# A change to a kernel

A Trainium2 kernel in Tile. Each change is traced through the code before it is run; then its result is given, and at the end why.

## The inputs

From the reference program:

~~~python
D_MODEL = 1024
BATCH = 1
SEQ = 2048
DEPTH = 1
DEC_BATCH = 1
DEC_SEQ = 256
PAST_LEN = 128
HEAD_DIM = 64
M_HEADS = 8
M_WIDTH = M_HEADS * HEAD_DIM
A_HEADS = 8
A_KV_HEADS = 2
A_WIDTH = A_HEADS * HEAD_DIM
KV_WIDTH = A_KV_HEADS * HEAD_DIM
MIX_WIDTH = M_WIDTH + A_WIDTH
N_GATES = 4 * M_HEADS
IN_COLS = 4 * M_WIDTH + N_GATES + A_WIDTH + 2 * KV_WIDTH
D_FF = 2816
CONV_W = 3
GRID_W = 64
CHUNK = 64
Q_BLOCK = 128
ROPE_THETA = 10000.0
EPS = 1e-6
kernel_name = "hybrid_mlstm_gqa_convffn_encoder"
_drawn_inputs = setup_inputs
def setup_inputs(seed: int = 0) -> dict:
    key = jax.random.key(seed)
    ks = jax.random.split(key, 20)
    nrm = jax.random.normal
    f32 = jnp.float32
    forget_bias = jnp.tile(jnp.linspace(3.0, 6.0, M_HEADS, dtype=f32), 2)
    b_gates = jnp.concatenate([
        0.1 * nrm(ks[0], (DEPTH, 2 * M_HEADS), f32),
        forget_bias[None] + 0.1 * nrm(ks[1], (DEPTH, 2 * M_HEADS), f32),
    ], axis=-1)
    conv_center = jnp.array([0.0, 1.0, 0.0], f32).reshape(1, 3, 1)
    return {
        "x_prompt": nrm(ks[2], (BATCH, SEQ, D_MODEL), f32),
        "x_sample": nrm(ks[3], (DEC_BATCH, DEC_SEQ, D_MODEL), f32),
        "w_in": nrm(ks[4], (DEPTH, D_MODEL, IN_COLS), f32) * D_MODEL ** -0.5,
        "b_gates": b_gates,
        "mh_norm_w": 1.0 + 0.05 * nrm(ks[5], (DEPTH, M_WIDTH), f32),
        "q_norm_w": 1.0 + 0.05 * nrm(ks[6], (DEPTH, HEAD_DIM), f32),
        "k_norm_w": 1.0 + 0.05 * nrm(ks[7], (DEPTH, HEAD_DIM), f32),
        "w_out": nrm(ks[8], (DEPTH, MIX_WIDTH, D_MODEL), f32) * MIX_WIDTH ** -0.5,
        "norm1_w": 1.0 + 0.05 * nrm(ks[9], (DEPTH, D_MODEL), f32),
        "norm2_w": 1.0 + 0.05 * nrm(ks[10], (DEPTH, D_MODEL), f32),
        "w_up": nrm(ks[11], (DEPTH, D_MODEL, 2 * D_FF), f32) * D_MODEL ** -0.5,
        "conv_w": conv_center + 0.3 * nrm(ks[12], (DEPTH, CONV_W, 2 * D_FF), f32),
        "conv_b": 0.01 * nrm(ks[13], (DEPTH, 2 * D_FF), f32),
        "w_down": nrm(ks[14], (DEPTH, D_FF, D_MODEL), f32) * D_FF ** -0.5,
        "final_norm_w": 1.0 + 0.05 * nrm(ks[15], (D_MODEL,), f32),
    }
def setup_inputs(seed=0):
    import zlib
    import numpy as np
    out = dict(_drawn_inputs(seed))
    spreads = {}
    factors = {'q_norm_w': 8.0, 'k_norm_w': 8.0, 'conv_b': 7.639, 'mh_norm_w': 3.215}
    for name, (base, spread) in spreads.items():
        noise = np.random.default_rng([zlib.crc32(name.encode()), seed]).standard_normal(out[name].shape)
        drawn = base * np.exp(spread * noise) if base else spread * noise
        out[name] = __import__('jax').numpy.asarray(drawn.astype(out[name].dtype))
    for name, factor in factors.items():
        out[name] = (out[name] * factor).astype(out[name].dtype)
    return out
~~~

## The kernel

This version passes the check below. Parts that the changes do not touch are left out, as marked.

~~~python
from contextlib import ExitStack, nullcontext
import numpy as np
import concourse.bass as bass
import concourse.tile as tile
from concourse import mybir
from concourse.masks import make_identity
F32 = mybir.dt.float32
F32R = mybir.dt.float32r
AF = mybir.ActivationFunctionType
ALU = mybir.AluOpType
AX = mybir.AxisListType
PSUM = bass.MemoryType.PSUM
DRAM = bass.MemoryType.DRAM
P = 128
D = 1024
NCC = D // P
T1, T2 = 2048, 256
T = T1 + T2
NT = T // P
NT1 = T1 // P
HD = 64
FF = 2816
NFC = FF // P
# ... lines 24 to 32 left out
BT = 256
NB = T // BT
# ... lines 35 to 48 left out
NP = NFC // 2
CG = 384
APRI = 1000
WB = 8
# ... lines 53 to 96 left out
def split(g, hi, lo, src, r, col=None):
    nc = g.nc
    nc.sync.dma_start(r, src)
    nc.scalar.activation(hi, r, AF.Copy, scale=1.0 if col is None else col)
    if col is None:
# ... lines 102 to 109 left out
def rstd_cols(g, sp, pp, sqs, n, ptag, name, bufs=1):
    nc = g.nc
    k = n // P
    ps = pp.tile([P, 512], F32, tag=ptag, name="rs_" + name, bufs=bufs)
    for t in range(k):
        for i, sq in enumerate(sqs):
            nc.tensor.matmul(ps[:, 504 + 2 * t:506 + 2 * t], sq[:, t * P:(t + 1) * P], g.ones, start=i == 0,
                             stop=i == len(sqs) - 1)
    r = sp.tile([P, 4], F32, tag="rcol", name="rcol_" + name)[:, 0:k]
    nc.vector.tensor_scalar(r, ps[:, 504:504 + 2 * k].rearrange("p (t o) -> p t o", o=2)[:, :, 0], EPS, None, ALU.add)
    nc.gpsimd.tensor_tensor(r, r, g.mhalf[:, 0:k], ALU.pow)
    return ps, r
# ... lines 122 to 125 left out
def rstd_bc(g, sp, pp, sqs, n, ptag, name, bufs=1):
    return rstd_rows(g, *rstd_cols(g, sp, pp, sqs, n, ptag, name, bufs), n)
def phase_a(g, tc, sw, st_x, after_x, after_mm, after_pj, wm):
    nc = g.nc
    with ExitStack() as st:
        sp = st.enter_context(tc.tile_pool(name="a_s", bufs=2, reuse_waits="tile"))
        cp = st.enter_context(tc.tile_pool(name="a_c", bufs=1, reuse_waits="tile"))
        pp = st.enter_context(tc.tile_pool(name="a_p", bufs=2, space=PSUM, reuse_waits="tile"))
# ... lines 134 to 139 left out
        pp.tile([P, 2, P], F32R, tag="pk", name="place_pk")
# ... lines 141 to 147 left out
        order = list(range(NT1, NT)) + list(range(NT1))
        first = [sw.tile([P, D], F32, tag="w", name=f"first{k}", bufs=WB) for k in range(8)]
        xw = [first[k].rearrange("p (c t) -> p c t", c=NCC) for k in range(NX0)]
        xs = {}
        def front_a(i):
            n = order.index(i)
# ... lines 154 to 163 left out
        def front_c(i):
            x = xs.pop(i)
# ... lines 166 to 171 left out
            ps = pp.tile([P, 2], F32, tag="rs", name=f"rs_a{i}", bufs=2)
# ... lines 173 to 176 left out
        def weights(cs):
            for c in cs:
                r = first[NX0 + c] if NX0 + c < 8 else sx.tile([P, D], F32, tag="x", name=f"ra{c}", bufs=3)
# ... lines 180 to 201 left out
        def mm(*tiles):
            pjs = [pj_.tile([P, 1024], F32, tag="pj", name=f"pj{i}", bufs=2) for i in tiles]
            cols = ((0, 512), (512, 800))
            if tiles[0] == order[0]:
# ... lines 206 to 212 left out
            for i in tiles:
                nTs.pop(i)
# ... lines 215 to 255 left out
        def gates(i0, n):
# ... lines 257 to 270 left out
            for i in range(i0, i0 + n):
# ... lines 272 to 276 left out
                pg = pp.tile([40, 2, P], F32, tag="pk", name=f"pg{i}")
# ... lines 278 to 280 left out
        def post2(i, kz):
            pk = pp.tile([P, 2, P], F32R, tag="pk", name=f"pk{i}")
# ... lines 283 to 287 left out
        front_a(order[0])
        front_b(order[0])
        weights(range(0, 3))
        front_a(order[1])
        front_c(order[0])
        weights(range(3, 6))
        front_b(order[1])
        front_a(order[2])
        weights(range(6, NCC))
        front_c(order[1])
        front_b(order[2])
        tables()
        front_c(order[2])
        tables2(slice(0, 2))
        front_a(order[3])
        prev = None
        steps = []
        for n, i in enumerate(order):
            pj, = mm(i)
            if n:
                post2(order[n - 1], prev)
# ... lines 309 to 312 left out
            with ExitStack() as behind:
                if n + 3 < NT:
                    behind.enter_context(tc.issue_after(front_b(order[n + 3]).ins))
                    front_c(order[n + 3])
# ... lines 317 to 319 left out
                prev = post_b(i, qk, r)
# ... lines 321 to 325 left out
                if wm:
                    wm.pop(0)()
            if n + 4 < NT:
                front_a(order[n + 4])
# ... lines 330 to 332 left out
            if n % 4 == 1:
                for _ in (steps.pop() if steps else ()):
# ... lines 335 to 337 left out
        for _ in steps[0]:
            pass
        post2(order[-1], prev)
def gate_math(g, tc):
# ... lines 342 to 349 left out
    with ExitStack() as st:
        sp = st.enter_context(tc.tile_pool(name="g_s", bufs=1, side="right", reuse_waits="tile"))
        pp = st.enter_context(tc.tile_pool(name="g_p", bufs=1, space=PSUM, side="right", reuse_waits="tile"))
# ... lines 353 to 361 left out
        end = (select("e_last", [[0, P]], -(P - 1), 1), select("e_first", [[0, P]], 0, -1))
# ... lines 363 to 365 left out
        pb = pp.tile([P, 2, NT, 8], F32, tag="pb", name="pb")
# ... lines 367 to 377 left out
        for i0 in range(0, NT, 6):
            pt = pp.tile([P, 6, 64], F32, tag="pt", name=f"gpt{i0}")
# ... lines 380 to 383 left out
        nm = sp.tile([P, 2, NT, 8], F32, name="nm")
        nc.vector.tensor_tensor(nm, b.rearrange("p n b h -> p b n h"), mt, ALU.subtract)
        pe = []
        for d in range(2):
            pe.append(pp.tile([P, 2, NT, 8], F32, tag="pb" if d else "pt", name=f"pe{d}"))
            for k, t in enumerate((mt, nm)):
                nc.tensor.matmul(pe[d][:, k].rearrange("p n h -> p (n h)"), end[d],
# ... lines 391 to 418 left out
        for i0 in range(0, NT, 4):
            n = min(4, NT - i0)
            pt = pp.tile([17, 4, P], F32, tag="pt", name=f"gnt{i0}")
# ... lines 422 to 426 left out
def attention(g, tc, s1, s2, pp):
    nc = g.nc
    sp = s1
# ... lines 430 to 440 left out
    def load_kv(grp, k0, k1, after=None):
# ... lines 442 to 444 left out
        sp = s2 if n == NT1 else s1
        kv[(grp, k0)] = parts = []
        for t0 in range(0, n, 4):
# ... lines 448 to 454 left out
            if after is not None:
# ... lines 456 to 482 left out
    def prep(n):
# ... lines 484 to 491 left out
        s.nm = "%d_%d" % s.qs[0][0:2]
        qz = qzs.pop(n)
        pq = pp.tile([P, 512], F32R, tag="sc", name="pq" + s.nm)
# ... lines 495 to 500 left out
        s.mx = sp.tile([P, 4, 4], F32, tag="mx", name="mx" + s.nm, bufs=2)
        s.nsp = -(-s.nk * P // 512)
        s.todo = [(t, z) for z in range(s.nsp) for t in range(s.nq)]
        return s
    def maxstep(s):
        t, z0 = s.todo.pop(0)
        w = min(512, s.nk * P - z0 * 512)
        ps = pp.tile([P, 512], F32, tag="sc", name=f"px{s.nm}_{t}_{z0}")
        nc.tensor.matmul(ps[:, 0:w], s.qq[:, t * P:(t + 1) * P], s.kv[z0][0][:, 0:w], start=True, stop=True)
        nc.vector.tensor_reduce(s.mx[:, t, z0:z0 + 1], ps[:, 0:w], AX.X, ALU.max)
    def prep2a(s):
        nq = s.nq
        s.m4 = sp.tile([P, 4], F32, tag="m4", name="m4" + s.nm, bufs=2)
        nc.vector.tensor_reduce(s.m4[:, 0:nq], s.mx[:, 0:nq, 0:s.nsp], AX.X, ALU.max)
        s.m4r = sp.tile([P, 4], F32R, tag="m4r", name="m4r" + s.nm, bufs=2)
        nc.vector.tensor_scalar(s.m4r[:, 0:nq], s.m4[:, 0:nq], -1.0, None, ALU.mult)
    def prep2b(s):
        pr = pp.tile([P, 512], F32, tag="sc", name="pr" + s.nm)
# ... lines 519 to 522 left out
    def scores(s, kp):
        N = s.N
        parts = []
        for z in range(2):
            ps = pp.tile([P, 512], F32, tag="sc", name=f"ps{s.nm}_{kp}_{z}")[:, 0:N]
# ... lines 528 to 538 left out
    def values(s, kp, parts):
        N = s.N
        if kp == 0:
            s.pv = pp.tile([P, 512], F32, tag="pv", name="pv" + s.nm, bufs=1)
        vs = [[v[:, (2 * kp + z) % 4, :] for v in s.kv[kp // 2][2]] for z in range(2)]
        todo = [(vs[z][k], parts[z][0]) for z in range(2) for k in range(2)] + [(vs[z][0], parts[z][1]) for z in range(2)]
        for k, (v, p) in enumerate(todo):
            nc.tensor.matmul(s.pv[0:HD if k in (1, 3) else P, 0:N], v, p, start=(kp == 0 and k == 0),
                             stop=(2 * kp + 2 == s.nk and k == 5))
    def fin1(s):
        N = s.N
        s.o1 = sp.tile([HD, 512], F32, tag="o1", name="o1" + s.nm, bufs=2)
        s.rs = sp.tile([HD, 512], F32, tag="rs", name="rs" + s.nm, bufs=1)
        nc.scalar.activation(s.o1[:, 0:N], s.pv[0:HD, 0:N], AF.Copy)
        nc.scalar.activation(s.rs[:, 0:N], s.pv[HD:P, 0:N], AF.Copy)
        s.left = list(range(0, N, P))
    def fin2(s):
        if s.left:
            r = s.rs[:, s.left[0]:s.left[0] + P]
            s.left.pop(0)
            nc.vector.reciprocal(r, r)
    def fin3(s):
        N = s.N
        nc.gpsimd.tensor_tensor(s.o1[:, 0:N], s.o1[:, 0:N], s.rs[:, 0:N], ALU.mult)
        for t0, (h, q0, q1) in part(s):
            r0 = HD * (h % 2)
            nc.gpsimd.dma_start(g.mix_d[q0 // 2:q1 // 2, r0:r0 + HD, 4 + h // 2].rearrange("n p t -> p n t"),
                                s.o1[:, t0 * P:(t0 + q1 - q0) * P].rearrange("p (n t) -> p n t", t=BT))
# ... lines 567 to 574 left out
    while cur.todo:
# ... lines 576 to 580 left out
    todo, fins = [], []
    def value():
        s, kp, parts = todo.pop(0)
        values(s, kp, parts)
        if kp == s.nk // 2 - 1:
            while fins:
                fins.pop(0)()
            fin1(s)
            fins.extend([lambda: fin2(s)] * 4 + [lambda: fin3(s), lambda: fin4(s)])
    for n in range(len(hbs)):
        nxt = prep(n + 1) if n + 1 < len(hbs) else None
# ... lines 592 to 594 left out
        for kp in range(nkp):
            todo.append((cur, kp, scores(cur, kp)))
# ... lines 597 to 600 left out
            if nxt is not None and nxt.todo:
                if n == len(hbs) // 2 - 1:
                    k = 2 * (kp - 2) - (nxt.nq * nxt.nsp - len(nxt.todo))
                else:
                    k = -(-len(nxt.todo) // max(nkp - kp - (MXZ if g.alone else MXE), 1))
                for i in range(k):
                    maxstep(nxt)
                    if i % 2:
                        yield 2 * A_MAX
                if not nxt.todo:
                    prep2a(nxt)
                    ready = nxt
            if len(todo) > PLAG:
                value()
                yield 0.6 * A_PAIR
            for _ in range(1 if kp < nkp - 1 else 2):
                if fins:
                    fins.pop(0)()
        if nxt is not None and nxt.todo:
            while nxt.todo:
                maxstep(nxt)
            prep2a(nxt)
            ready = nxt
# ... lines 624 to 626 left out
        cur = nxt
    while todo:
        yield A_PAIR
        value()
    while fins:
        fins.pop(0)()
def mlstm(g, tc, s1, sp, sw, sn, pj_, pm):
    nc = g.nc
    mhw = s1.tile([P, 4], F32, tag="mhw", name="mhw", bufs=1)
# ... lines 636 to 640 left out
    def weights(p):
# ... lines 642 to 651 left out
        for b in range(NB):
            s.kT.append(s1.tile([P, BT], F32, tag="kT", name=f"mkT{p}_{b}", bufs=NB))
            s.qb.append(s1.tile([P, 2, 2, P], F32, tag="qb", name=f"qb{p}_{b}", bufs=NB))
            s.va.append(s1.tile([P, 2, 2, 65], F32, tag="va", name=f"va{p}_{b}", bufs=NB))
# ... lines 656 to 661 left out
    def proj(s, b):
        nm = f"{s.p}_{b}"
# ... lines 664 to 666 left out
        pj = pj_.tile([P, 2, BT], F32, tag="mj", name="mj" + nm, bufs=MJ)
# ... lines 668 to 675 left out
        og = s1.tile([P, 2, P], F32, tag="og", name="og" + nm, bufs=1)
        pv = pj_.tile([P, 2, BT], F32, tag="mj", name="mv" + nm, bufs=MJ)
# ... lines 678 to 680 left out
        for o in range(2):
# ... lines 682 to 684 left out
            nc.scalar.activation(og[:, o], pv[:, o, P:BT], AF.Tanh, scale=g.rch[:, i:i + 1])
        nc.gpsimd.memset(s.va[b][:, :, :, 64:65], 1.0)
        nc.scalar.dma_start(g.og_d[s.p, b], og)
    def proj_halves(s, b, w0, name):
        nm = f"{s.p}_{b}"
# ... lines 690 to 692 left out
        pj = pj_.tile([P, 2, BT], F32, tag="mj", name=name + nm, bufs=MJ)
# ... lines 694 to 697 left out
    def proj_kv(s, b):
        pj = proj_halves(s, b, 0, "mj")
        nc.scalar.activation(s.kT[b], pj[:, 0], AF.Copy)
        s.vT = s1.tile([P, BT], F32, tag="og", name=f"vT{s.p}_{b}", bufs=1)
# ... lines 702 to 710 left out
    def proj_qo(s, b):
        og = s.og[b] = s1.tile([P, BT], F32, tag="ogT", name=f"ogT{s.p}_{b}", bufs=OTB)
# ... lines 713 to 723 left out
    def projT(s, b):
        nm = f"{s.p}_{b}"
# ... lines 726 to 728 left out
        kt = s1.tile([P, 2, P], F32, tag="kt", name="mkt" + nm, bufs=1)
        nc.scalar.activation(kt, pt, AF.Copy)
        for o in range(2):
            i = 2 * b + o
            kw = s.kw[i] = s1.tile([P, 2, 2, 64], F32, tag="kw", name=f"kw{s.p}_{i}", bufs=KWB)
# ... lines 734 to 736 left out
    def upd(s, i):
        nm = f"{s.p}_{i}"
        kw = s.kw.pop(i)
# ... lines 740 to 763 left out
    def out_m(s, i, o):
# ... lines 765 to 768 left out
        if s.p < LASTP:
            if i % 2 == 0:
                s.og = s1.tile([P, 2, P], F32, tag="ogT", name=f"ogr{s.p}_{i}", bufs=OTB)
# ... lines 772 to 778 left out
    def out_b(s, i, o):
        nm = f"{s.p}_{i}"
# ... lines 781 to 791 left out
        o.s1 = sp.tile([P, 2, 2, 65], F32, tag="s1", name="s1" + nm, bufs=S1B)
        nc.vector.tensor_tensor(o.s1, pI.rearrange("p h d e -> p d h e"),
                                tm[:, i, 2, :, s.hs].unsqueeze(3).to_broadcast([P, 2, 2, 65]), ALU.mult)
    def out_c(s, i, o):
        nm = f"{s.p}_{i}"
        s1 = o.s1
# ... lines 798 to 801 left out
        nc.vector.tensor_tensor(s1, pN, s1, ALU.add)
        dn = sp.tile([P, 2, 2], F32, tag="dn", name="dn" + nm, bufs=4)
        nc.vector.scalar_tensor_tensor(dn, s1[:, :, :, 64], -1.0, s1[:, :, :, 64], ALU.mult, ALU.max)
        nc.vector.tensor_tensor(dn, dn, tm[:, i, 3, :, s.hs], ALU.max)
        nc.vector.reciprocal(dn, dn)
        nc.vector.tensor_tensor(s1[:, :, :, 0:64], s1[:, :, :, 0:64],
                                dn.unsqueeze(3).to_broadcast([P, 2, 2, 64]), ALU.mult)
        hh = o.hh = sp.tile([P, 2, 64], F32, tag="hh", name="hh" + nm, bufs=DLAG)
        nc.vector.tensor_tensor(hh, s1[:, 0, :, 0:64], s1[:, 1, :, 0:64], ALU.add)
        ms = sp.tile([P, 2], F32, tag="mms", name="mms" + nm, bufs=4)
        for h in range(2):
            nc.scalar.activation(s1[:, 0, h, 0:64], hh[:, h, :], AF.Square, scale=0.125, accum_out=ms[:, h:h + 1])
# ... lines 814 to 820 left out
    def out_d(s, i, o):
        nm = f"{s.p}_{i}"
        pT = pm.tile([P, P], F32, tag="m", name="mT" + nm)
        nc.tensor.transpose(pT, o.hh.rearrange("p h d -> p (h d)"), g.ident)
        mx = sp.tile([P, P], F32, tag="mmx", name="mmx" + nm, bufs=2)
        if s.p < LASTP:
            nc.scalar.activation(mx, pT, AF.Copy, scale=mhw[:, s.p:s.p + 1])
        else:
            nc.vector.tensor_tensor(mx, pT, s.og[i // 2][:, (i % 2) * P:(i % 2) * P + P], ALU.mult)
        (nc.scalar if s.p < LASTP else nc.sync).dma_start(g.mix_d[i // 2, :, s.p, (i % 2) * P:(i % 2) * P + P], mx)
    def proj_steps(s):
        for b in range(NB + 2):
            if b < NB:
                (proj if s.p < LASTP else proj_kv)(s, b)
                if s.p == LASTP:
                    vback(s, b)
            if 2 <= b:
                with tc.high_priority(offset=MPRI):
                    upd(s, 2 * b - 4)
                    upd(s, 2 * b - 3)
            yield (6 if s.p < LASTP else 3) if b < NB else 0.5
            if 1 <= b <= NB:
                with tc.high_priority(offset=MPRI):
                    projT(s, b - 1)
            yield (6 if s.p < LASTP else 3) if b < NB else 0.5
    def out_steps(s):
        os_ = {}
        s.og = {}
        for i in range(NT + DLAG):
            if s.p == LASTP and i % 2 == 0 and i < NT:
                proj_qo(s, i // 2)
            if DLAG <= i:
                with tc.high_priority(offset=MPRI):
                    out_d(s, i - DLAG, os_.pop(i - DLAG))
            for lag, f in ((3, out_c), (2, out_b), (4, out_n), (1, out_a)):
                if lag <= i < NT + lag:
                    with tc.high_priority(offset=MPRI):
                        f(s, i - lag, os_[i - lag])
            if i == 0:
                os_[i] = out_l(s, i)
            if i + 1 < NT:
                with tc.issue_after(os_[i - DMB + 2].power) if i >= DMB - 2 else nullcontext():
                    os_[i + 1] = out_l(s, i + 1)
            if i < NT:
                with tc.issue_after(os_[i + 1].load.ins) if i + 1 < NT else nullcontext():
                    out_m(s, i, os_[i])
            yield (2.7 if s.p < LASTP else OW3) if i < NT else 1
    s = weights(0)
    yield from proj_steps(s)
    for p in range(4):
        with tc.high_priority(offset=MPRI):
            recur(s)
        outs = out_steps(s)
        if p < 3:
            s2 = weights(p + 1)
            ps = proj_steps(s2)
            for _ in range(4):
                yield next(outs)
            while True:
                a, b = next(outs, None), next(ps, None)
                if a is None and b is None:
                    break
                yield (a or 0) + (b or 0)
            s = s2
        else:
            yield from outs
def phase_c(g, sn, sp, pp, wps):
    nc = g.nc
    wo = ([], [])
    stage = []
    g.normed = set()
    def weights(k, c):
        w = wps[k].tile([P, 2, 512], F32R, tag="w", name=f"wo{c}_{k}", bufs=WB)
        wo[k].append(w)
        if k == 0:
            t = g.raw.tile([P, 512], F32, tag="raw", name=f"ro{c}_{k}", bufs=2)
        else:
            if c % 4 == 0:
                stage.append(sp.tile([P, 4, 512], F32, tag="x", name=f"ro{c}_{k}", bufs=2))
            t = stage[-1][:, c % 4]
# ... lines 901 to 907 stand in the diff
                if n and (n == 1 or n % 2 == 0):
                    m = sp.tile([P, 2, BT], F32R, tag="mx", name=f"cmx{b}_{c}", bufs=MXB)
                else:
                    m = sn.tile([P, 2, BT], F32R, tag="nT", name=f"cmx{b}_{c}", bufs=NTB)
                nc.sync.dma_start(f32(m[:, 1]), g.mix_d[b, :, c])
# ... lines 913 to 921 stand in the diff
            for c in range(NCC):
                for k, (a, h) in enumerate(((0, 0), (0, 1), (1, 0))):
                    nc.tensor.matmul(po[:, o], wo[z // 2][c][:, a, n], mx[c][:, h, :],
                                     start=(c == 0 and k == 0), stop=(c == NCC - 1 and k == 2))
                if c % 4 == 3:
                    yield
    def post(b, z, x, po, acc):
        xz = x[:, 2 * z:2 * z + 2]
        nc.vector.tensor_tensor(xz, po, xz, ALU.add)
        if z % 2:
            g.st.dma_start(g.x1_d[:, 2 * z - 2:2 * z + 2, b * BT:(b + 1) * BT], x[:, 2 * z - 2:2 * z + 2])
# ... lines 933 to 942 stand in the diff
            nc.vector.scalar_tensor_tensor(x[:, z], x[:, z], g.n2w[:, z:z + 1], r, ALU.mult, ALU.mult)
            if z % 4 == 3:
                if b * BT < N2A:
                    g.st.dma_start(g.n2_d[0][:, z - 3:z + 1, b * BT:(b + 1) * BT], x[:, z - 3:z + 1])
                if b * BT >= N2B:
                    g.st.dma_start(g.n2_d[1][:, z - 3:z + 1, b * BT - N2B:(b + 1) * BT - N2B], x[:, z - 3:z + 1])
        g.normed.add(b)
# ... lines 950 to 983 stand in the diff
    return {k: pool.tile([P, NCC // 2, 2, NH], F32R, tag="n" + k, name=f"n{k}_{b}", bufs=1) for k in which}
def n2_load(g, ops, b, k, engs=("vector", "vector")):
    nc = g.nc
    n = (DT[b + 1] - DT[b]) // 2
    if k[0] == "t":
        i, h = SUMS[k]
        src = g.n2t_d[b, i, :, :, h]
    else:
        t = DT[b] - (0, N2B)[b] + n * (int(k[1]) - 1)
        src = g.n2_d[b][:, NCC // 2 * (int(k[0]) - 1):, t:t + n]
    for z in range(0, NCC // 2, 2):
        hi, lo = (ops[k][:, z:z + 2, a, 0:n] for a in range(2))
        nc.sync.dma_start(f32(lo), src[:, z:z + 2, 0:n])
        nc.scalar.activation(hi, f32(lo), AF.Copy)
        getattr(nc, engs[z // 2]).tensor_tensor(lo, f32(lo), f32(hi), ALU.subtract)
SUMS = {"t1": (0, 0), "t3": (0, 1), "t4": (1, 0), "t2": (1, 1)}
def n2_sums(g, pool, b, c, engs=("gpsimd",) * 4, tag="tc", bufs=3):
    nc = g.nc
    n = (DT[b + 1] - DT[b]) // 2
    m = n // 2
    for z in range(2):
        rs = []
        for k in range(2):
            r = pool.tile([P, NH], F32, tag=tag, name=f"rn{b}_{c}_{z}_{k}", bufs=bufs)[:, 0:n]
            r = r.rearrange("p (h t) -> p h t", h=2)
            src = g.n2_d[b][:, c + NCC // 2 * k, DT[b] - (0, N2B)[b]:DT[b + 1] - (0, N2B)[b]].rearrange("p (h t) -> p h t", h=2)
            nc.gpsimd.dma_start(r, src[:, :, z * m:z * m + m])
            rs.append(r)
        (b11, b12), (b21, b22) = ((r[:, 0], r[:, 1]) for r in rs)
        for eng, (o, p, q) in zip(engs, ((b11, b12, b11), (b12, b22, b12), (b22, b22, b11), (b21, b21, b22))):
            getattr(nc, eng).tensor_tensor(o, p, q, ALU.subtract)
        for k in range(2):
            nc.gpsimd.dma_start(g.n2t_d[b, k, :, c, :, z * m:z * m + m], rs[k])
def up_load(g, pools, b, jj):
    pool = pools[g.nup % 2]
    g.nup += 1
    rs = [pool.tile([P, D], F32, tag="raw", name=f"ru{b}_{jj + k}", bufs=2) for k in range(2)]
    for k, r in enumerate(rs):
        g.nc.sync.dma_start(r, g.w_up[jj + k].rearrange("p c n -> p (c n)"))
    return rs
# ... lines 1024 to 1030 stand in the diff
    nm = f"{b}_{jj}"
    r1, r2 = rs or up_load(g, s1, b, jj)
    h = D // 2
    a11, a12, a21, a22 = r1[:, 0:h], r1[:, h:D], r2[:, 0:h], r2[:, h:D]
    t1, t2, t4 = (s1[0].tile([P, h], F32, tag="tmp", name=f"tw{k}_{nm}", bufs=3) for k in (1, 2, 4))
    def mul(p, k, src, add=False):
        i = g.nwu = (g.nwu + 1) % WU
        w = s1[i // 3].tile([P, 2, NCC // 2, P], F32R, tag="wu", name=f"wu{k}_{nm}", bufs=3 if i < 3 else WU - 3)
        hi, lo = (w[:, a].rearrange("p c n -> p (c n)") for a in range(2))
        nc.scalar.activation(hi, src, AF.Copy)
        nc.vector.tensor_tensor(lo, src, f32(hi), ALU.subtract)
        for z in range(2):
            for c in range(NCC // 2):
                for i, (aa, bb) in enumerate(((0, 0), (0, 1), (1, 0))):
                    nc.tensor.matmul(p[:, z], w[:, aa, c, :], ops[k][:, c, bb, z * m:z * m + m],
                                     start=c == 0 and i == 0 and not add, stop=c == NCC // 2 - 1 and i == 2,
# ... lines 1047 to 1053 stand in the diff
    nc.gpsimd.tensor_tensor(t4, a12, t2, ALU.subtract)
    def rest(u1, u2):
        u11, u12, u21, u22 = (u[:, k * n:k * n + n].rearrange("p (z t) -> p z t", z=2) for u in (u1, u2) for k in range(2))
        def copy(o, p):
            nc.scalar.activation(o, p, AF.Copy)
        def add(o, p, q):
            nc.vector.tensor_tensor(o, p, q, ALU.add)
        copy(u11, p1)
        add(u11, p2, u11)
        mul(p1, "t2", t2, True)
        copy(u12, p1)
        p3 = bank("c" + nm)[:, :, 0:m]
        mul(p3, "t1", t1)
        copy(u21, p3)
        mul(p1, "t3", a21, True)
        add(u22, p1, u21)
        mul(p3, "22", t4, True)
        add(u12, p3, u12)
        mul(p1, "t4", a22, True)
        copy(u21, p1)
    return rest
DOPS = ("11", "21", "t4", "t2", "t3", "t1", "22")
def phase_u(g, tc, s1, pd, ops, first):
    nc = g.nc
    ND = T // BLK
    groups = [list(range(j, j + 2)) for j in range(0, NFC, 2)]
    with ExitStack() as st:
        sa = st.enter_context(tc.tile_pool(name="d_a", bufs=1, reuse_waits="tile"))
        for k in range(YB):
            sa.tile([P, BLK], F32, tag="y", name=f"place_y{k}", bufs=YB)
        for k in range(3):
            sa.tile([P, NH], F32, tag="tc", name=f"place_tc{k}", bufs=3)
        sp = st.enter_context(tc.tile_pool(name="d_s", bufs=2, reuse_waits="tile"))
        for k in range(2):
            sp.tile([P, D], F32, tag="raw", name=f"place_raw{k}", bufs=2)
        for k in range(WU - 3):
            sp.tile([P, 2, NCC // 2, P], F32R, tag="wu", name=f"place_wu{k}", bufs=WU - 3)
        for k in range(2):
            sp.tile([P, 2], F32, tag="yc", name=f"place_yc{k}", bufs=2)
        s1.append(sp)
        cp = st.enter_context(tc.tile_pool(name="d_c", bufs=1, reuse_waits="tile"))
        cw = cp.tile([P, 4, 2 * NFC], F32, name="cw")
        NC = NW - BLK
        carry = cp.tile([P, 2 * NFC, NC], F32, name="carry")
        sl = st.enter_context(tc.tile_pool(name="d_l", bufs=1, reuse_waits="tile"))
        late = n2_ops(sl, 0, ("t4", "22"))
        su = st.enter_context(tc.tile_pool(name="d_u", bufs=1, reuse_waits="tile"))
        for k in range(UB):
            su.tile([P, NW], F32, tag="u", name=f"place_u{k}", bufs=UB)
        sl2 = st.enter_context(tc.tile_pool(name="d_r", bufs=1, reuse_waits="tile"))
        late.update(n2_ops(sl2, 0, ("t3", "t1")))
        late = {k: late[k] for k in LATE}
        for k, e in zip(LATE, P0):
            n2_load(g, late, 0, k, engs=e)
        ops.update(late)
        nc.sync.dma_start(cw, g.conv)
        def bank(nm):
            return banks(g, pd[(g.nbank + 1) // 2 % 2], "p" + nm)
        for b in range(ND):
            nn = DT[b + 1] - DT[b]
            if b:
                ops = n2_ops(s1[0], b, EARLY)
                ops.update(n2_ops(sl, b, ("t4", "22")))
                ops.update(n2_ops(sl2, b, ("t3", "t1")))
                for k, e in zip(OPS, P1):
                    n2_load(g, ops, b, k, engs=e)
            def up(j):
                rest = first.pop(0) if first else up_start(g, s1, bank, ops, b, j)
                us = [su.tile([P, NW], F32, tag="u", name=f"u{b}_{j + k}", bufs=UB) for k in range(2)]
                o = NC if b else 1
                rest(*(u[:, o:o + nn] for u in us))
                return [conv(j + k, u) for k, u in enumerate(us)]
            def conv(jj, u):
                if b:
                    nc.scalar.activation(u[:, 0:NC], carry[:, jj, :], AF.Copy)
                if b < ND - 1:
                    nc.scalar.activation(carry[:, jj, :], u[:, BLK:NW], AF.Copy)
                y = sa.tile([P, BLK], F32, tag="y", name=f"y{b}_{jj}", bufs=YB)
                nc.scalar.activation(y, u[:, 1:1 + BLK], AF.Identity, scale=cw[:, 1, jj:jj + 1], bias=cw[:, 3, jj:jj + 1])
                cut = T1 - b * BLK
                if cut < BLK:
                    yc = sp.tile([P, 2], F32, tag="yc", name=f"yc{b}_{jj}", bufs=2)
                    nc.scalar.activation(yc, y[:, cut - 1:cut + 1], AF.Copy)
                for k, (s, e) in ((0, (0 if b else 1, BLK)), (2, (0, BLK if b < ND - 1 else BLK - 1))):
                    nc.vector.scalar_tensor_tensor(y[:, s:e], u[:, s + k:e + k], cw[:, k, jj:jj + 1], y[:, s:e],
                                                   ALU.mult, ALU.add)
                if cut < BLK:
                    for t, k in ((cut - 1, 0), (cut, 2)):
                        nc.scalar.activation(y[:, t:t + 1], u[:, t + k:t + k + 1], AF.Identity,
                                             scale=cw[:, k, jj:jj + 1], bias=yc[:, t - cut + 1:t - cut + 2])
# ... lines 1144 to 1146 left out
            for gi, gr in enumerate(groups):
                if b < ND - 1 and SG <= gi < SG + NCC // 2:
                    n2_sums(g, sa, b + 1, gi - SG)
                ygs = up(gr[0] + NFC)
# ... lines 1151 to 1166 left out
def phase_e(g, tc, pd):
# ... lines 1168 to 1170 left out
    with ExitStack() as st:
# ... lines 1172 to 1202 left out
        def sums(p, r):
# ... lines 1204 to 1257 left out
        def norm(hf, z, extra=()):
            ps = banks(g, pd[(g.nbank + 1) // 2 % 2], f"r{hf}_{z}")
# ... lines 1260 to 1279 left out
        def fetch_w(n):
            while wq and n > 0:
                k = wq.pop(0)
                ws[k] = weight(*k)
                n -= 1
        def fetch_t(n):
            while tq and n > 0:
                k = tq.pop(0)
# ... lines 1288 to 1291 left out
        todo = {}
        SZ = NP * G3
        def at(n, f):
            todo.setdefault(n, []).append(f)
# ... lines 1296 to 1299 left out
        for p in range(NP):
            if p + 1 < NP:
                at(4 * p, lambda p=p: load_sums(p + 1))
            at(4 * p + 1, lambda p=p: sums(p, sr4[p]))
# ... lines 1304 to 1319 left out
        for i, k in enumerate(DOPS):
            for z in range(G3):
                end = i == 6 and z == G3 - 1
                ps = [banks(g, pd[(g.nbank + 1) // 2 % 2], f"e{k}_{z}_{m}")[:, :, 0:CG] for m in range(2)]
# ... lines 1324 to 1329 left out
                def update(m):
                    def part(o, hf):
                        return C(o, hf)[:, 2 * m:2 * m + 2, z * CG:(z + 1) * CG]
                    for q, src in UPD[k]:
                        if src is None:
# ... lines 1335 to 1340 left out
                if end:
                    fetch_t(1)
                    qs = []
                    for m in range(2):
                        for p in range(NP):
                            mul(p, (2 * m, 2 * m + 1))
                            for f in todo.pop(n + p, ()) if m == 0 else ():
# ... lines 1348 to 1356 left out
                for p in range(NP):
# ... lines 1358 to 1362 left out
                    for f in todo.pop(n + p, ()):
# ... lines 1364 to 1366 left out
        assert not todo
def body(tc, aps, phases="abcd"):
# ... lines 1369 to 1373 left out
    with ExitStack() as st:
        dp = st.enter_context(tc.tile_pool(name="dram", bufs=1, space=DRAM))
        kp = st.enter_context(tc.tile_pool(name="konst", bufs=1))
        def pool(stack, name, **kw):
            return stack.enter_context(tc.tile_pool(name=name, reuse_waits="tile", **kw))
        def dram(name, shape):
            setattr(g, name, dp.tile(shape, F32, name=name))
        dram("n1_d", [NB, P, NCC, 2, 2, P])
        g.n2_d = [dp.tile([P, NCC, n], F32, name=f"n2_d{k}") for k, n in enumerate((N2A, T - N2B))]
        dram("n2t_d", [len(DT) - 1, 2, P, NCC // 2, 2, NH])
        dram("mix_d", [NB, P, NCC, BT])
        dram("x1_d", [P, NCC, T])
        g.a_d = [dp.tile([7, P, min(TG, NP - p), TW], F32, name=f"a_d{p}") for p in range(0, NP, TG)]
        g.s_d = [[dp.tile([P, D // 2], F32, name=f"s_d{k}_{p}") for p in range(NP)] for k in range(4)]
        dram("q_d", [NT, P, 8, P])
        dram("k_d", [2, P, T])
        dram("v_d", [2, 2, P, NT, HD])
        dram("nm_d", [NT, 17, P])
        dram("og_d", [4, NB, P, 2, P])
        g.ident = kp.tile([P, P], F32, name="ident")
        make_identity(nc, g.ident)
        g.identr = kp.tile([P, P], F32R, name="identr")
        nc.vector.tensor_copy(g.identr, g.ident)
        g.mhalf = kp.tile([P, 16], F32, name="mhalf")
        nc.gpsimd.memset(g.mhalf, -0.5)
        g.ones = kp.tile([P, 2], F32, name="ones")
        nc.gpsimd.memset(g.ones, 1.0)
        g.rc = kp.tile([P, NT], F32, name="rc")
        g.rch = kp.tile([P, NT], F32, name="rch")
        nw = kp.tile([P, 3, NCC], F32, name="nw")
        nc.sync.dma_start(nw, g.norms)
        g.n1w, g.n2w, g.fw = (nw[:, k] for k in range(3))
        s_wo = st.enter_context(ExitStack())
        with ExitStack() as s2:
            ab = pool(s2, "ab", bufs=1)
            g.tm = ab.tile([P, NT, 4, 2, 8], F32, name="tm")
            g.dec = ab.tile([P, 4, 2, NT], F32, name="dec")
            sw = pool(s_wo, "m_w", bufs=1, side="right")
            g.raw = pool(s_wo, "m_r", bufs=2, side="right")
            s_m = s2.enter_context(ExitStack())
            with ExitStack() as s3:
                rp = pool(s3, "rowp", bufs=1)
                g.rows = rp.tile([40, 2, T], F32, name="rows")
                g.gtm = rp.tile([P, NT, 2, 16], F32, name="gtm")
                def after_x():
                    g.sn = pool(s_wo, "m_n", bufs=1, side="right")
                def after_mm():
                    g.sm = pool(s_m, "m_s", bufs=2, side="right")
                def after_pj():
                    g.pj = pool(s_m, "m_j", bufs=MJ, space=PSUM, side="right")
                g.wm0 = []
                def wm(c):
                    w = sw.tile([P, 2, 512], F32R, tag="w", name=f"wm0_{c}", bufs=WB)
                    load_split(g, w[:, 0, :], w[:, 1, :], g.w_m[0, c], g.raw, f"rm0_{c}", RST, g.n1w[:, c:c + 1], bufs=2)
                    g.wm0.append(w)
                phase_a(g, tc, sw, s3.enter_context(ExitStack()), after_x, after_mm, after_pj,
                        [lambda c=c: wm(c) for c in range(NCC)])
                gate_math(g, tc)
            sm2 = pool(s_m, "m_o", bufs=2, side="right")
            pm = pool(s_m, "m_p", bufs=MB, space=PSUM, side="right")
            sk = pool(s2, "b_k", bufs=1)
            sa = pool(s2, "b_s", bufs=2)
            pa = pool(s2, "b_p", bufs=SCB, space=PSUM)
            def after_m():
                s_m.close()
                swo = pool(s_wo, "wo", bufs=1, side="right")
                sc = pool(s_wo, "c_s", bufs=2, side="right")
                pc = pool(s_wo, "c_p", bufs=2, space=PSUM, side="right")
                return phase_c(g, g.sn, sc, pc, (sw, swo))
            rest = run_both(g, tc, attention(g, tc, sa, sk, pa), mlstm(g, tc, g.sm, sm2, sw, g.sn, g.pj, pm), after_m)
        s5 = st.enter_context(ExitStack())
        pd = [pool(s5, "d_u", bufs=1, space=PSUM)]
        g.nbank = -1
        with ExitStack() as s2:
            s1 = pool(s2, "d_1", bufs=2)
            ops = n2_ops(s1, 0, EARLY)
            for tag, shape, n, dt in (("wu", [P, 2, NCC // 2, P], 3, F32R), ("tmp", [P, D // 2], 3, F32), ("raw", [P, D], 2, F32)):
                for k in range(n):
                    s1.tile(shape, dt, tag=tag, name=f"place_{tag}{k}_1", bufs=n)
            s1 = [s1]
# ... lines 1454 to 1466 stand in the diff
        phase_e(g, tc, pd)
        for n in list(aps):
            if n.startswith("dbg_"):
                nc.sync.dma_start(aps[n], getattr(g, n[4:])[:])
def run_both(g, tc, a, m, after_m):
    nm = (NT * 6 + 1) + 2 * (NT * 8.7 + 4) + (NT * 5.7 + 4) + NT * OW3
    g.mixed = set()
    g.alone = False
    da, dm = next(a), 0.0
    with ExitStack() as st:
        while dm is not None:
            if da is None or dm > nm - M_END or dm * g.a_total < LEAD * da * nm:
                s = next(m, None)
                dm = None if s is None else dm + s
            else:
                s = next(a, None)
                da = None if s is None else da + s
        c = after_m()
        g.alone = True
        st.enter_context(tc.manual_schedule(engines={mybir.EngineType.PE}))
        need, cost = next(c)
        have = 0.0
        pace = C_ALL / (g.a_total - da)
        while da is not None:
            while have >= cost and (need is None or need in g.mixed):
                have -= cost
                need, cost = next(c)
            with tc.high_priority(offset=APRI):
                s = next(a, None)
            da = None if s is None else da + s
            have = min(have + (s or 0) * pace, 2 * cost)
    return c
def rope_table():
    row = np.repeat(np.arange(T1 // 64, dtype=np.float32), 64)
    col = np.tile(np.arange(64, dtype=np.float32), T1 // 64)
    inv = (np.float32(10000.0) ** (-np.arange(16, dtype=np.float32) / np.float32(16))).astype(np.float32)
    ar, ac = row[:, None] * inv, col[:, None] * inv
    ang = np.concatenate([ar, ar, ac, ac], axis=-1)
    sgn = np.repeat(np.array([-1, 1, -1, 1], np.float32), 16)
    return np.ascontiguousarray(np.stack([np.cos(ang), np.sin(ang) * sgn], axis=1).astype(np.float32))
_OUTS = [("yT", (NCC, P, T))]
def layout(inputs):
    x = np.concatenate([inputs["x_prompt"][0], inputs["x_sample"][0]], axis=0)
    w_in = inputs["w_in"][0]
    def col(v):
        return v.reshape(-1, P).T
    w_m = w_in[:, :ACOL].reshape(NCC, P, 4, 4, P).transpose(3, 0, 1, 2, 4)
    w_m = np.concatenate([w_m[:LASTP], w_m[LASTP:][:, :, :, [1, 2, 0, 3]]], axis=0)
    arrays = {
        "xT": x.reshape(NT, P, NCC, P).transpose(0, 3, 2, 1),
        "w_a": np.concatenate([w_in[:, ACOL + 32:ACOL + 800], w_in[:, ACOL:ACOL + 32]], axis=1).reshape(NCC, P, 800),
        "w_m": w_m.reshape(4, NCC, P, 512),
        "w_up": inputs["w_up"][0].reshape(NCC, P, 2 * NFC, P).transpose(2, 1, 0, 3),
        "conv": np.stack([col(inputs["conv_w"][0, k]) for k in range(3)] + [col(inputs["conv_b"][0])], axis=1),
        "norms": np.stack([col(inputs[n].reshape(-1)) for n in ("norm1_w", "norm2_w", "final_norm_w")], axis=1),
        "mhw": col(inputs["mh_norm_w"][0].reshape(-1)),
        "rope": rope_table(),
    }
    for n in ("b_gates", "q_norm_w", "k_norm_w", "w_out", "w_down"):
        arrays[n] = inputs[n]
    return {n: np.ascontiguousarray(a) for n, a in arrays.items()}
def kernel(**inputs):
    import concourse.bacc as bacc
    from concourse.bass_utils import run_bass_kernel_spmd
    nc = bacc.Bacc("TRN2", target_bir_lowering=False, num_devices=1)
    arrays = layout(inputs)
    aps = {}
    for n, a in arrays.items():
        aps[n] = nc.dram_tensor(n, a.shape, mybir.dt.from_np(a.dtype), kind="ExternalInput").ap()
    for n, s in _OUTS:
        aps[n] = nc.dram_tensor(n, s, F32, kind="ExternalOutput").ap()
    with tile.TileContext(nc, schedule_with_timeline_sim=True) as tc:
        body(tc, aps, "agbcd")
    r = run_bass_kernel_spmd(nc, [arrays], core_ids=[0])
    y = np.ascontiguousarray(r.results[0]["yT"].reshape(D, T).T)
    return y[None, :T1], y[None, T1:]
~~~

## The check

Each version is built for the chip and then run in the instruction-level simulator with its race detector on. The run must end, and the outputs must be finite and agree with the reference within bounds. A version can fail by a data race, a semaphore race, a deadlock, NaN or inf, wrong values, a read of memory that it has not written, or a refusal by the build. The simulator fills memory that was never written with NaN and refuses most reads of bytes that still belong to an earlier tile. Tile gives a tile its slot at its first write; tiles of one tag take their slots in the order in which the code first writes them, while other ready work may be reordered; a deadlock over slots is found when the kernel is built.

## Change 1, to the kernel above

~~~diff
--- before.py
+++ after.py
@@ -901,7 +901,6 @@
         split(g, w[:, 0, :], w[:, 1, :], g.w_out[0, c * P:c * P + P, 512 * k:512 * k + 512], t)
     def loads(n, b):
         mx = []
-        x = sp.tile([P, NCC, BT], F32, tag="x", name=f"cx{b}", bufs=2)
         for z in range(4):
             for o in range(2):
                 c = 2 * z + o
@@ -913,9 +912,12 @@
                 nc.scalar.activation(m[:, 0], f32(m[:, 1]), AF.Copy)
                 nc.vector.tensor_tensor(m[:, 1], f32(m[:, 1]), f32(m[:, 0]), ALU.subtract)
                 mx.append(m)
+        return mx
+    def residual(b):
+        x = sp.tile([P, NCC, BT], F32, tag="x", name=f"cx{b}", bufs=2)
         for t in range(2):
             nc.sync.dma_start(x[:, :, t * P:(t + 1) * P], g.xT[2 * b + t])
-        return x, mx
+        return x
     def mm(b, z, mx, po):
         for o in range(2):
             n = slice(((2 * z + o) % 4) * P, ((2 * z + o) % 4 + 1) * P)
@@ -933,10 +935,13 @@
         q = acc if z == 0 else sp.tile([P, 2, BT], F32, tag="sq", name=f"csq{b}_{z}", bufs=1)
         nc.scalar.activation(q, xz, AF.Square, scale=1.0 / 32.0)
         if z:
-            nc.gpsimd.tensor_tensor(acc, acc, q, ALU.add)
+            (nc.vector if b == order[-1] and z == 3 else nc.gpsimd).tensor_tensor(acc, acc, q, ALU.add)
     def tail_a(b, x, acc):
-        nc.gpsimd.tensor_tensor(acc[:, 0], acc[:, 0], acc[:, 1], ALU.add)
-        return rstd_cols(g, sp, pp, [acc[:, 0]], BT, "r", f"c{b}")
+        return rstd_cols(g, sp, pp, acc, BT, "r", f"c{b}")
+    def fold(b, x, acc):
+        s = sp.tile([P, BT], F32, tag="fold", name=f"cfold{b}", bufs=1)
+        nc.gpsimd.tensor_tensor(s, acc[:, 0], acc[:, 1], ALU.add)
+        return b, x, [s]
     def tail_b(b, x, ps, r):
         r = rstd_rows(g, ps, r, BT)
         for z in range(NCC):
@@ -950,34 +955,42 @@
     for k in range(2):
         for c in range(NCC):
             weights(k, c)
-    sums = list(range(NCC // 2))
+    sums = g.sums = list(range(NCC // 2))
     order = (*range(NB - 2), NB - 1, NB - 2)
     nxt = loads(0, 0)
+    x = residual(0)
     yield None, C_LEAD
     prev = None
     for n, b in enumerate(order):
-        x, mx = nxt
+        mx = nxt
         for z in range(4):
             if z == 1 and n + 1 < NB:
                 yield 2 * order[n + 1], C_MM
                 nxt = loads(n + 1, order[n + 1])
             po = pp.tile([P, 2, BT], F32, tag="po", name=f"po{b}_{z}")
             for k, _ in enumerate(mm(b, z, mx, po)):
-                if z == 1 and k == 0 and prev is not None:
-                    tail_b(*prev)
+                if prev is not None and z == 1 and k == 1:
+                    prev = (*prev[0:2], *tail_a(*prev))
+                if z == 2 and k == 1:
+                    if prev is not None:
+                        tail_b(*prev)
+                    if n + 1 < NB:
+                        xn = residual(order[n + 1])
                 if z < 3 or k < 3:
                     yield None, C_MM
             if z == 0:
                 if prev is not None:
-                    prev = (*prev[0:2], *tail_a(*prev))
+                    prev = fold(*prev)
                 acc = sp.tile([P, 2, BT], F32, tag="acc", name=f"cacc{b}", bufs=1)
             post(b, z, x, po, acc)
-            if (n, z) > (5, 0) and sums:
+            if (n, z) > (5, 1) and sums:
                 n2_sums(g, sp, 0, sums.pop(0), tag="rn", bufs=2)
         prev = (b, x, acc)
-    def end():
-        tail_b(*prev[0:2], *tail_a(*prev))
-    g.c_end = end
+        x = xn
+    def end_a():
+        b, x, acc = prev
+        g.c_rows = (b, x, *tail_a(b, x, [acc[:, 0], acc[:, 1]]))
+    g.c_end = (end_a, lambda: tail_b(*g.c_rows))
 OPS = ("11", "21", "t2", "t1", "t3", "22", "t4")
 EARLY, LATE = OPS[:3], OPS[3:]
 def n2_ops(pool, b, which):
@@ -1024,7 +1037,7 @@
 def banks(g, pool, name):
     k = g.nbank = g.nbank + 1
     return pool.tile([P, 2, 512], F32, tag=f"p{k % 2}", name=name, bufs=1)
-def up_start(g, s1, bank, ops, b, jj, rs=None):
+def up_start(g, s1, bank, ops, b, jj, rs=None, between=()):
     nc = g.nc
     n = (DT[b + 1] - DT[b]) // 2
     m = n // 2
@@ -1047,7 +1060,11 @@
                                      skip_group_check=add)
     p1, p2 = bank("a" + nm)[:, :, 0:m], bank("b" + nm)[:, :, 0:m]
     mul(p1, "11", a11)
+    for f in between[0:1]:
+        f()
     mul(p2, "21", a12)
+    for f in between[1:]:
+        f()
     nc.gpsimd.tensor_tensor(t1, a21, a22, ALU.add)
     nc.gpsimd.tensor_tensor(t2, t1, a11, ALU.subtract)
     nc.gpsimd.tensor_tensor(a21, a11, a21, ALU.subtract)
@@ -1454,13 +1471,14 @@
             g.nup, g.nwu = 0, -1
             rs = up_load(g, s1, 0, NFC)
             todo = [lambda k=k: n2_load(g, ops, 0, k) for k in EARLY]
-            for _ in rest:
-                if todo:
-                    todo.pop(0)()
-            for f in todo:
-                f()
-            first = [up_start(g, s1, lambda nm: banks(g, pd[(g.nbank + 1) // 2 % 2], "p" + nm), ops, 0, NFC, rs)]
-            g.c_end()
+            with tc.manual_schedule(engines={mybir.EngineType.PE}):
+                for _ in rest:
+                    if todo and not g.sums:
+                        todo.pop(0)()
+                for f in todo:
+                    f()
+                first = [up_start(g, s1, lambda nm: banks(g, pd[(g.nbank + 1) // 2 % 2], "p" + nm), ops, 0, NFC, rs,
+                                  g.c_end)]
             s_wo.close()
             pd.append(pool(s5, "d_v", bufs=1, space=PSUM))
             phase_u(g, tc, s1, pd, ops, first)
~~~

### Trace

**Step 1. Hunks in order.**
- H1: the `x` tile (pool `sp` = `c_s`, tag "x", bufs=2) leaves `loads`.
- H2: `loads` returns `mx` only; new `residual(b)` allocates `cx{b}` and issues its two sync DMAs.
- H3: the last block's `z == 3` add moves to VectorE; `tail_a` takes a list; new `fold` writes tag "fold", [P, 256] F32, bufs=1.
- H4: `g.sums` is exposed; `fold` runs at z=0, `tail_a` at z=1,k=1, `tail_b` and `residual` at z=2,k=1; the `n2_sums` threshold goes from (5,0) to (5,1); `g.c_end` becomes a pair.
- H5, H6: `up_start` calls `between[0]` after `mul(p1, "11")` and `between[1]` after `mul(p2, "21")`.
- H7: the rest of phase C and `up_start` go under `manual_schedule` for PE; `n2_load` of EARLY waits for `g.sums` to be empty.

**Step 2. Indices.** NB = 2304/256 = 9, so `order` = (0,1,2,3,4,5,6,8,7). `mm` yields at c=3 and c=7 for each o, so k = 0..3 and k=1 occurs for every z. At n=0, `prev` is None and `xn = residual(1)` runs at z=2. At n=8, `n + 1 < NB` fails and `x = xn` rebinds the old `cx7`. `prev = (b, x, acc)` comes before that line and holds `cx7` correctly.

**Step 3. Tuple shapes.** `fold(b, x, acc)` returns `(b, x, [s])`. `tail_a(*prev)` passes `[s]` as `sqs` and returns `(ps, r)`, so `prev` = `(b, x, ps, r)`, which matches `tail_b(b, x, ps, r)`. `end_a` passes `[acc[:, 0], acc[:, 1]]`. The arities all agree.

**Step 4. Tag "x" slots.** The tag holds two `stage` tiles (`ro0_1`, `ro4_1`), then cx0, cx1, and so on. cx0 needs the first stage slot, whose readers are in `split` and come earlier. cx1 needs the second. At n=1, z=2, k=1, `tail_b` of block 0 is written before `residual(2)`. Does cx2 wait on something behind it? cx0's readers are `post` (with its `x1_d` stores), `tail_b`'s in-place scale and the `n2_d` stores on `g.st`, all earlier in the code. Instructions behind cx2's DMA on sync include the next `loads`, which `tail_b` does not need. The same holds up to n=7, where cx7 takes block 5... the two live tiles there are cx6 (prev) and cx8 (current), so cx7 takes cx6's slot, right after `tail_b` of block 6. No cycle forms.

**Step 5. First read of x.** `post(b, 0, x, ...)` of trip n+1 reads the tile that `residual` loaded in trip n, both halves t=0,1. `residual(0)` covers trip 0. All bytes are written before the read. `xT` is an input, so the load needs no `g.mixed` gate.

**Step 6. Tags "acc" and "fold", bufs=1.** At z=0, `fold` reads old `acc` on GpSimd and then the new `acc` is written by the Square. `fold` is the old tile's last reader and depends on the previous trip's adds. `cfold` of trip n is read by the `rstd_cols` matmuls at z=1,k=1, and the next `cfold` is written a trip later. `s` is written whole, [P, 256], under its own name. Growth is 1 KiB per partition; the pool total cannot be formed from the printed lines.

**Step 7. PSUM tag "r", bufs=1.** `tail_a` at z=1,k=1 writes `ps[:, 504:508]`. `rstd_rows` at z=2,k=1 uses the same tile, and its body is left out. The next "r" tile is written at z=1 of the next trip, after VectorE's reads in `tail_b`. In PE program order the sequence is: z1 k0-1, rs matmuls, z1 k2-3, z2 k0-1, rows, and so on. The `po` tile of z=2 needs the slot freed by `post` of z=0, which is earlier. The rs matmuls are issued while a `po` group sequence is open, at the boundary between o=0 and o=1. `po` and `rs` are separate tiles, each padded to its own bank, so no bits are shared. The tag set of `c_p` is unchanged.

**Step 8. Two-operand group in `end_a`.** At t=0 there is i=0 with start on columns 504:506, then i=1 accumulating with stop. At t=1 start is on 506:508. The Trainium skill, "PSUM — Partial Sum Buffer", states that a first matmul clears the bank's written bits on the 32-partition quadrants it writes, but not the data, and that two groups open at once in the same bank and quadrant cannot both use `first_mm`. The t=0 group closes before t=1 starts, so its data survives. The sum over both halves equals the removed GpSimd add up to rounding.

**Step 9. VectorE add.** `acc` and `q` are both full-partition SBUF F32 tiles starting at partition 0, which is a legal `tensor_tensor`. Its neighbours on VectorE are `xz = po + xz` and `mul`'s `lo` subtract. The order against GpSimd's z=2 write of `acc` is a tracked tile dependency.

**Step 10. `n2_sums` reads of `n2_d[0]`.** Block 4's `tail_b` moves from (5,1,k0) to (5,2,k1). The first sum moves from after `post` at (5,1) to after `post` at (5,2), so it still follows block 4's stores. The four sums now fall at (5,2), (5,3), (6,0), (6,1). Could one need block 5? Before the change the first sum, at (5,1), read the whole DT[0]:DT[1] range while block 5's `tail_b` stood at (6,1). A read of block 5 there would have failed, so the range ends within blocks 0..4. All four sums come after the last writer.

**Step 11. `n2_load` of EARLY.** "t2" reads `n2t_d[0, 1, :, :, 1]`, which all four sums write. The new test `not g.sums` sees the same list object that `sums.pop(0)` empties, so these loads are written only after the fourth sum. If `run_both` already passed (6,1), the list is empty at the start. "11" and "21" read `n2_d[0]` inside the DT[0]:DT[1] range, covered by Step 10. Leftovers run in `for f in todo`. The gate closes the read.

**Step 12. `between` under manual PE order.** The PE order is mul "11", the `end_a` matmuls, mul "21", then `rstd_rows`. `end_a` needs the final `acc`, written earlier, and the "r" slot, freed by block 8's `tail_b` at (8,2). `mul` needs `ops`, `rs` and "wu" slots, none of which depend on block 7's tail. `tail_b` of block 7 stores to `n2_d[1]`, which phase U reads later in the code. `p1` and `p2` live in pool `d_u`, apart from `c_p`. `c_s` and `c_p` close at `s_wo.close()`, after `up_start` returns. `n2_load` DMAs on sync that wait for sums depend only on earlier code. The earlier `manual_schedule` of `run_both` ended with its ExitStack, so the two are not nested.

**Step 13. Forecast.** No certain fault appears. The riskiest access is the `n2t_d` and `n2_d[0]` read after `tail_b` was delayed. It is closed by `(n, z) > (5, 1)` and `if todo and not g.sums`. The reuse of tag "x" is closed by `tail_b(*prev)` standing before `residual`. The residual risks are 1 KiB of added SBUF and the fixed PE order, neither shown to fail by the printed lines. The version is expected to pass.

Verdict before the run: it passes the check (chance of passing: 85 in 100).

### Result

The version passed the check. It also gave the right result on a Trainium2 chip.

## Why change 1 passed

A near version produced NaN or inf:

~~~text
NonfiniteError: n2t_d_63 has 74240 nan elements, 50%
~~~

From that version to this one:

~~~diff
--- before.py
+++ after.py
@@ -956,5 +956,5 @@
         for c in range(NCC):
             weights(k, c)
-    sums = list(range(NCC // 2))
+    sums = g.sums = list(range(NCC // 2))
     order = (*range(NB - 2), NB - 1, NB - 2)
     nxt = loads(0, 0)
@@ -1474,5 +1474,5 @@
             with tc.manual_schedule(engines={mybir.EngineType.PE}):
                 for _ in rest:
-                    if todo:
+                    if todo and not g.sums:
                         todo.pop(0)()
                 for f in todo:
~~~

The weakest place was the read of `n2t_d` by `n2_load`. EARLY is ("11", "21", "t2"), and for "t2" the source is `g.n2t_d[b, i, :, :, h]`, which spans all four values of `c`. Each `n2_sums` call writes one `c`. The change moved the sums one step later with `(n, z) > (5, 1)`, so they fall at (5,2), (5,3), (6,0) and (6,1).

The deciding rule is how Tile tracks dependencies. Tile draws read-after-write edges from accesses in the order the code writes them, so a load written before its writer does not wait for it.

In the near version `if todo:` popped one load per yield of `rest`, whatever the state of the sums. The "t2" load then came before at least the last sum, and the run reported "n2t_d_63 has 74240 nan elements, 50%". Each load DMA reads two slices, `src[:, z:z + 2, 0:n]`. The count 74240 is 128 × 580, half of 128 × 2 × 580. That fits one such DMA with one of its two slices unwritten, if `n` is 580; `DT` is left out, and the message does not name the slice.

The passing version closes this with `sums = g.sums = list(range(NCC // 2))` and `if todo and not g.sums:`. `sums.pop(0)` and its `n2_sums` call run inside one resumption of the generator, so an empty list means all four writers are already in the code. The near version on a chip: not run.

The trace in hindsight. Step 11 decided it: it tied "t2" to the four sums and closed the read with `not g.sums`, the line whose absence gave the NaN. Step 4 starts to tie cx7 to block 5 and corrects itself to cx6's slot in the same sentence.

Step 10 rested on the left-out `DT`, inferring the range from the earlier passing version. Step 7 rested on the left-out `rstd_rows`. Step 4 took the `stage` readers from the partly printed `split`. Step 11 left open where `run_both` stops. The near run indicates that it stops before the last sum, so the gate is needed. The pass settles both doubts of Step 13: the added 1 KiB `fold` tile fits, and the fixed PE order gives no deadlock.

To carry over. When a change delays the writers of a DRAM scratch tensor inside a generator that another loop interleaves with loads, check that each load of that tensor is written in the code after the last writer of the part that it reads. An explicit gate on the writers' progress secures this; a count of yields does not.
